# A change to a kernel

A Trainium2 kernel in raw Bass. Each change is traced through the code before it is run; then its result is given, and at the end why.

## The inputs

From the reference program:

~~~python
D_MODEL = 1024
BATCH = 1
SEQ = 256
DEPTH = 2
DEC_BATCH = 8
DEC_SEQ = 8
PAST_LEN = 2048
PAGE_SIZE = 128
A_HEADS = 8
A_HEAD = 64
A_WIDTH = A_HEADS * A_HEAD
LORA_W = 64
LORA_A = 64
LORA_G = 160
SHIFT_W = 3 * A_WIDTH + LORA_W + LORA_A + LORA_G
A_SPLITS = [A_WIDTH, 2 * A_WIDTH, 3 * A_WIDTH, 3 * A_WIDTH + LORA_W, 3 * A_WIDTH + LORA_W + LORA_A]
GN_EPS_A = 64e-5
B_HEADS = 8
B_DK = 64
B_DV = 128
B_QK = B_HEADS * B_DK
B_V = B_HEADS * B_DV
RET_W = 2 * B_QK + 2 * B_V
RET_CHUNK = 128
ROPE_BASE = 10000.0
GN_EPS_B = 1e-5
IN_W = SHIFT_W + RET_W + 2 * D_MODEL
D_FF = -(-8 * D_MODEL // (3 * 256)) * 256
RMS_EPS = 1e-6
kernel_name = 'hybrid_rwkv7_retention_decoder'
_drawn_inputs = setup_inputs
def setup_inputs(seed: int = 0) -> dict:
    key = jax.random.key(seed)
    ks = jax.random.split(key, 32)
    f32 = jnp.float32
    nrm = lambda k, shape, s: jax.random.normal(k, shape, f32) * s
    gain = lambda k, shape: 1.0 + 0.05 * jax.random.normal(k, shape, f32)
    return {
        'x_prompt': nrm(ks[0], (BATCH, SEQ, D_MODEL), 1.0),
        'x_sample': nrm(ks[1], (DEC_BATCH, DEC_SEQ, D_MODEL), 1.0),
        'state_wkv': nrm(ks[2], (DEPTH, DEC_BATCH, A_HEADS, A_HEAD, A_HEAD), 0.1),
        'state_ret': nrm(ks[3], (DEPTH, DEC_BATCH, B_HEADS, B_DK, B_DV), 0.1),
        'state_shift': nrm(ks[4], (DEPTH, DEC_BATCH, SHIFT_W), 1.0),
        'norm_mix_pre': gain(ks[5], (DEPTH, D_MODEL)),
        'w_in': nrm(ks[6], (DEPTH, D_MODEL, IN_W), D_MODEL ** -0.5),
        'mu_shift': jax.random.uniform(ks[7], (DEPTH, SHIFT_W), f32),
        'w0': jax.random.uniform(ks[8], (DEPTH, A_WIDTH), f32, -6.0, 0.0),
        'lora_w_up': nrm(ks[9], (DEPTH, LORA_W, A_WIDTH), 0.5 * LORA_W ** -0.5),
        'a0': nrm(ks[10], (DEPTH, A_WIDTH), 0.3),
        'lora_a_up': nrm(ks[11], (DEPTH, LORA_A, A_WIDTH), 0.5 * LORA_A ** -0.5),
        'lora_g_up': nrm(ks[12], (DEPTH, LORA_G, A_WIDTH), LORA_G ** -0.5),
        'k_k': 0.85 + 0.02 * jax.random.normal(ks[13], (DEPTH, A_WIDTH), f32),
        'k_a': gain(ks[14], (DEPTH, A_WIDTH)),
        'r_k': nrm(ks[15], (DEPTH, A_HEADS, A_HEAD), 0.1),
        'gn_a_gain': gain(ks[16], (DEPTH, A_WIDTH)),
        'gn_a_bias': nrm(ks[17], (DEPTH, A_WIDTH), 0.02),
        'w_out_a': nrm(ks[18], (DEPTH, A_WIDTH, D_MODEL), A_WIDTH ** -0.5),
        'gn_b_gain': gain(ks[19], (DEPTH, B_V)),
        'gn_b_bias': nrm(ks[20], (DEPTH, B_V), 0.02),
        'w_out_b': nrm(ks[21], (DEPTH, B_V, D_MODEL), B_V ** -0.5),
        'w_o': nrm(ks[22], (DEPTH, D_MODEL, D_MODEL), D_MODEL ** -0.5),
        'norm_mix_post': gain(ks[23], (DEPTH, D_MODEL)),
        'norm_ffn_pre': gain(ks[24], (DEPTH, D_MODEL)),
        'w_ffn_gate': nrm(ks[25], (DEPTH, D_MODEL, D_FF), D_MODEL ** -0.5),
        'w_ffn_up': nrm(ks[26], (DEPTH, D_MODEL, D_FF), D_MODEL ** -0.5),
        'w_ffn_down': nrm(ks[27], (DEPTH, D_FF, D_MODEL), D_FF ** -0.5),
        'norm_ffn_post': gain(ks[28], (DEPTH, D_MODEL)),
    }
def setup_inputs(seed=0):
    import zlib
    import numpy as np
    out = dict(_drawn_inputs(seed))
    spreads = {}
    factors = {'gn_a_bias': 3.285, 'gn_b_bias': 2.971}
    for name, (base, spread) in spreads.items():
        noise = np.random.default_rng([zlib.crc32(name.encode()), seed]).standard_normal(out[name].shape)
        drawn = base * np.exp(spread * noise) if base else spread * noise
        out[name] = __import__('jax').numpy.asarray(drawn.astype(out[name].dtype))
    for name, factor in factors.items():
        out[name] = (out[name] * factor).astype(out[name].dtype)
    return out
~~~

## The kernel

This version passes the check below. Parts that the changes do not touch are left out, as marked.

~~~python
import numpy as np
import concourse.bass as bass
from concourse import mybir
from concourse.alu_op_type import AluOpType as ALU
from contextlib import ExitStack
DEPTH, D, KT = 2, 1024, 8
TP, NSEQ, SEQ_S = 256, 8, 8
TS = NSEQ * SEQ_S
T = TP + TS
HP, C = 4, 64
NST = HP + 1
NCHUNK = TP // C
DFF = 2816
FK = DFF // 128
A_W, B_QK, B_V = 512, 512, 1024
SHIFT_W = 1824
ZA = 15
ZW = 1 + TP + NSEQ * (1 + SEQ_S)
T_ZA, T_QK, T_V, T_GATE, T_GAB = 0, 15, 23, 31, 39
T_WOA, T_WOB, T_WO, T_GU, T_DOWN, NT = 55, 59, 67, 75, 119, 141
G_WOA, G_WOB, G_WO, G_GU, G_DOWN, NG = 55, 63, 71, 79, 123, 131
RING, EARLY, OPEN = 3, 6, 5
LN_EXP, SIGMOID, SILU = "natural_log_exp_and_others", "sigmoid_and_others", "silu_and_others"
X_GROUPS = ((0, 1), (1, 2), (2, 4), (4, 6), (6, 8))
FIRST_WEIGHTS = (0, 2, 3)
OPEN_FIRST = [(step - 2 * i, i) for step in range(12) for i in range(3) if 0 <= step - 2 * i < 8]
OPEN_FIRST[6:6] = [("sum", 0), ("sum", 1)]
OPEN_FIRST[11:11] = [("pick", 0)]
OPEN_NEXT = [(k, i) for k in range(4) for i in range(2)] + [(k, 2) for k in range(4)] + [(k, 0) for k in range(4, 8)] \
    + [("sum", 0), ("sum", 1), (4, 1), (5, 1), (6, 1), ("pick", 0), (7, 1)] + [(k, 2) for k in range(4, 8)]
X_GROUP_OF = [i for i, (a, b) in enumerate(X_GROUPS) for _ in range(a, b)]
DECAY = float(np.exp(-0.5))
RMS_EPS, EPS_A, EPS_B = 1e-6, 64e-5, 1e-5
KK_SCALE = 2.0 ** 20
PV = {}
for _n, _w in (("mix_pre", 8), ("mix_post", 8), ("ffn_pre", 8), ("ffn_post", 8), ("mu", ZA), ("w0", 4), ("a0", 4),
               ("k_k", 4), ("k_a", 4), ("r_k", 4), ("gna_g", 4), ("gna_b", 4), ("gnb_g", 8), ("gnb_b", 8)):
    PV[_n] = (sum(w for _, w in PV.values()), _w)
NPV = sum(w for _, w in PV.values())
F_ID, F_BLK, F_PICK, F_ONES, F_I2, F_BD, F_SEQ, F_EPS, NFX = 0, 128, 256, 384, 512, 576, 578, 586, 589
M_X1T, M_X1, M_STRT, M_STR, M_INC, M_LT, M_LOW, M_RST = 0, 64, 128, 256, 384, 512, 576, 832
NMK = M_RST + T
R_D, R_DS, R_DQ, R_DK, R_KE, R_QX, NRC = 0, 2048, 2304, 2816, 2832, 2864, 2928
GAMMA8 = [float((1.0 - 2.0 ** (-5.0 - h)) ** 8) for h in range(8)]
LORA = (0, 4, 1, 5, 2, 6, 3, 7, 8, 9, 10, 11)
ZPLAN = [("za", j) for j in range(6)] + [("act", 0)] + [("za", j) for j in (6, 7)] + [("lora", i) for i in range(4)] + [("za", 8)] \
    + [("lora", i) for i in range(4, 8)] + [("za", 9), ("kk", 0)] + [("lora", i) for i in range(8, 12)] \
# ... lines 48 to 63 stand in the diff
    name = text.rstrip("0123456789")
    ns = [int(t) for t in text[len(name):]]
    return name, ns[0] if len(ns) == 2 else 0, ns[-1]
def on_act(job):
    name, lv, s = job
# ... lines 69 to 76 stand in the diff
SEQ = [("w", 0), ("u", 0), ("ys", 0), ("w", 1), ("u", 1), ("as0", SAMPLE), ("ys", 1), ("w", 2), ("as1", SAMPLE), ("u", 2),
       ("as2", SAMPLE), ("ys", 2), ("as3", SAMPLE), ("w", 3), ("w", SAMPLE), ("u", 3), ("u", SAMPLE), ("ys", 3), ("y", SAMPLE),
       ("s0", SAMPLE), ("s1", SAMPLE), ("s2", SAMPLE), ("s3", SAMPLE)]
V_FIRST = max(j for j, _ in PIECE_AT.values()) + 1
FILL_AFTER = {("w", 0): [("turn", 0)], ("u", 0): [("turn", 1)], ("ys", 0): [("tile", 4)], ("w", 1): [("turn", 2)],
              ("u", 1): [("turn", 3)], ("ys", 1): [("tile", 5)], ("w", 2): [("turn", 4)], ("ys", 2): [("tile", 6)],
              ("as3", SAMPLE): [("turn", 5)], ("w", 3): [("tile", 7)], ("w", SAMPLE): [("turn", 6)], ("u", 3): [("turn", 7)]}
LOWS_AFTER = {("ys", 0): (5, 6), ("ys", 1): (7,), ("ys", 2): (8,), ("w", 3): (9,), ("y", SAMPLE): (10,)}
TAIL = [("gate", 0), ("s", 0), ("mean", 0), ("mean", 1), ("s", 1), ("gate", 1), ("s", 2), ("mean", 2), ("mean", 3), ("gate", 2),
        ("var", 0), ("var", 1), ("s", 3), ("var", 2), ("var", 3)]
BONUS_AFTER = [("as0", SAMPLE), ("as1", SAMPLE), ("as2", SAMPLE), ("as3", SAMPLE)]
TAIL_USES = [n for n in TAIL if n[0] not in ("s", "gate")]
SEQ_AT = {n: i + 1 for i, n in enumerate(SEQ)}
EVAC = [q for n in SEQ if n[0] not in ("as0", "as1", "as2") for q in ([("state", n[1]), n] if n[0] == "ys" else [n])]
EVAC_AT = {n: i + 1 for i, n in enumerate(EVAC)}
OPS_AFTER = {("u", SAMPLE): [("x0", SAMPLE)], ("y", SAMPLE): [("x1", SAMPLE)], ("s0", SAMPLE): [("x2", SAMPLE)],
             ("s1", SAMPLE): [("x3", SAMPLE)]}
OPS = [n for step in SEQ for n in OPS_AFTER.get(step, [])]
OPS_AT = {n: i + 1 for i, n in enumerate(OPS)}
def seq_place(name, c):
    if c == SAMPLE:
        return {"w": (3, 0), "u": (3, 256), "y": (3, 0), "w'": (3, 0), "y'": (3, 256)}[name]
    return {"w": (0, 0), "u": (0, 256), "y": (1, 0), "s": (1, 256), "w'": (5, 0), "s'": (5, 0), "y'": (5, 256)}[name]
BESIDE = {("u", 0): [("y'", 0), ("s'", 0)], ("as0", SAMPLE): [("w'", SAMPLE)], ("as1", SAMPLE): [("y'", SAMPLE)]}
for _c in range(1, NCHUNK):
    BESIDE |= {("ys", _c - 1): [("w'", _c)], ("w", _c): [("s'", _c)], ("u", _c): [("y'", _c)]}
ASIDE = [n for step in SEQ for n in BESIDE.get(step, [])]
ASIDE_AT = {n: i + 1 for i, n in enumerate(ASIDE)}
FILL = (2, 2, 1)
ACT_STEPS, DVE_STEPS, POOL_STEPS = 13, 243, 18
def program(nc, x_t, wts, pvec, lora, shift0, fixed, rmask, trig, rconst, wkv_st, ret_d, ret_t,
            y_t, wkv_p, wkv_s, ret_p, ret_s, shift_o):
    F32, F32R = mybir.dt.float32, mybir.dt.float32r
    ACT = mybir.ActivationFunctionType
    AX = mybir.AxisListType
    ctx = ExitStack()
    with ctx:
        def sb(name, cols, dt=F32):
            return ctx.enter_context(nc.sbuf_tensor(name, [128, cols], dt))
        KB = 1024
        arena_base = -(-nc.sbuf_base // 32) * 32
        sb("arena", 126 * KB // 4 + 8)
        def at(name, kb, cols, dt=F32):
            assert kb * KB + cols * 4 <= 126 * KB
            return nc.alloc_sbuf_tensor_at(name, [128, cols], dt, offset=int(arena_base + kb * KB))
        w_raw = [sb(f"w_raw{i}", 1024) for i in range(RING)]
        w_hi = [sb(f"w_hi{i}", 1024, F32R) for i in range(RING)]
        w_lo = [sb(f"w_lo{i}", 1024, F32R) for i in range(RING)]
        x = sb("x", 8 * T)
        h_hi, h_lo = sb("h_hi", 8 * T + 64, F32R), sb("h_lo", 8 * T + 64, F32R)
        ya_base = -(-nc.sbuf_base // 32) * 32
        ya_hi, ya_lo = sb("ya_hi", 4 * T, F32R), sb("ya_lo", 4 * T, F32R)
# ... lines 129 to 136 left out
        sig, cs, p_in, p_prev, p_inv, a_gate, kk, tmp4 = (at(n, 5 * i, 4 * T) for i, n in enumerate(
            ("sig", "cs", "p_in", "p_prev", "p_inv", "a_gate", "kk", "tmp4")))
        xt, makt, e_sq, m_sq = (at(n, 5 * i, 1280) for i, n in enumerate(("xt", "makt", "e_sq", "m_sq")))
        x_sq, v_st = at("x_sq", 113.75, 1280), at("v_st", 119, 1280)
# ... lines 141 to 143 left out
        ar = at("ar", 60, 2560)
        b_st, k_st = at("b_st", 70, 1280), at("k_st", 75, 1280)
        zs = at("zs", 80, ZA * T)
        mrb, mrk = at("mrb", 83.75, 1280), at("mrk", 88.75, 1280)
# ... lines 148 to 175 left out
        o_pair = [at(f"o_pair{hp}", kb, 2 * T) for hp, kb in enumerate((92, 20, 24, 28))]
# ... lines 177 to 189 left out
        core = [ctx.enter_context(nc.psum_tensor(f"core{i}", [128, 512], F32)) for i in range(5)]
# ... lines 191 to 247 left out
        round_done, = many(len(JOBS), "round_done")
        round_v, = many(len(V_OPS), "round_v")
        round_a, = many(len(A_OPS), "round_a")
# ... lines 251 to 301 left out
        def pairs(t, s, w):
            return t[:, s * 4 * w:(s + 1) * 4 * w].rearrange("p (m c) -> p m c", m=4)
        def step_mats(t, c, w):
            if c == SAMPLE:
                return pairs(t, HP, w)
# ... lines 307 to 329 left out
        def mask(o):
            return bc(mk[:, o:o + C], 1, 4)
        def kind(s, o):
            return o + C * (s == HP)
        def made(layer, op):
            if op in V_AT:
                return round_v(layer, V_AT[op])
            return round_a(layer, A_AT[op])
        def emptied(layer, job):
            name, lv, s = job
            return made(layer, job if on_act(job) else (PARTS.get(name, (name,))[-1], lv, s))
# ... lines 341 to 343 left out
        def round_bank(job):
            return banks[(JOB_AT[job] - 1) % ROUND_BANKS]
        block = ctx.enter_context(nc.Block())
        @block.sync
        def _(sp):
# ... lines 349 to 352 left out
            for i in range(4):
                cols = slice(2 * i * T, (2 * i + 2) * T)
# ... lines 355 to 357 left out
            def swaps(layer):
                sp.wait_ge(*round_v(layer, len(V_OPS)))
# ... lines 360 to 364 left out
            for n in range(len(FIRST_WEIGHTS), DEPTH * NT):
                weights(n)
                if n % NT == T_V + max(LOW_AT.values()) + RING:
                    swaps(n // NT)
            for i, (lo, hi) in enumerate(X_GROUPS):
# ... lines 370 to 373 left out
        def _(pool):
            def plus_one(t, s):
                return pool.tensor_tensor(pairs(t, s, C), pairs(t, s, C), bc(i2, 1, 4), ALU.add)
# ... lines 377 to 381 left out
            for layer in range(DEPTH):
                for op in P_OPS:
                    name, lv, s = op
                    if name == "xt":
                        pool.wait_ge(*made(layer, op))
                        plus_one(xt, s).then_inc(round_p.sem, 1)
                    elif name == "x":
                        pool.wait_ge(*made(layer, op))
                        plus_one(x_sq, s).then_inc(round_p.sem, 1)
                    elif name == "kt":
                        pool.wait_ge(*made(layer, op))
                        for t, o in ((makt, M_STRT), (mrk, M_INC)):
                            ins = pool.tensor_tensor(pairs(t, s, C), pairs(t, s, C), mask(kind(s, o)), ALU.mult)
                        ins.then_inc(round_p.sem, 1)
                    elif name == "p":
                        pool.wait_ge(*made(layer, ("m", 0, s)))
                        if lv >= 3:
                            pool.wait_ge(*round_done(layer, JOB_AT["e", lv - 2, s]))
                        pool.tensor_tensor(pairs(p_sq[lv % 2], s, C), pairs(m_sq, s, C), mask(M_LOW + C * (lv - 1)), ALU.mult)\
                            .then_inc(round_p.sem, 1)
                    else:
                        if name == "k":
                            pool.wait_ge(*b_ready(layer, 1))
                        t, dec = (k_st, k_dec) if name == "k" else (b_st, b_dec)
                        pool.tensor_tensor(by_seq(h4(dec)), by_seq(pairs(t, s, C)),
# ... lines 407 to 432 left out
                for hp in range(HP):
# ... lines 434 to 436 left out
                    elif hp >= 2:
# ... lines 438 to 445 left out
        def _(act):
# ... lines 447 to 458 left out
            made = [0]
            def high_all(upto):
                while made[0] <= min(upto, DEPTH * NT - 1):
                    n = made[0]
# ... lines 463 to 466 left out
                    made[0] += 1
# ... lines 468 to 482 left out
            for layer in range(DEPTH):
# ... lines 484 to 515 left out
                def lora_out(n):
# ... lines 517 to 521 left out
                    elif i < 8:
# ... lines 523 to 560 left out
                for i, slot in enumerate(ROUNDS, 1):
                    for job in map(named, slot.split()):
                        if not on_act(job):
                            continue
                        name, lv, s = job
                        act.wait_ge(*round_done(layer, JOB_AT[job]))
                        if name == "kt":
                            p128 = round_bank(job)[:, :].rearrange("p (m c) -> p m c", m=4)
                            act.activation(pairs(makt, s, C), ar_of(p128, 0), ACT.Copy)
                            act.activation(pairs(mrk, s, C), ar_of(p128, 1), ACT.Copy).then_inc(round_a.sem, 1)
                            continue
                        to = {"vt": pairs(v_st, s, C), "m": pairs(m_sq, s, C), "e": pairs(e_sq, s, C),
                              "tk": pairs(tok, s, 128)[:, :, 0:C], "tb": pairs(tok, s, 128)[:, :, C:2 * C]}[name]
                        act.activation(to, round_bank(job)[:, 0:256].rearrange("p (m c) -> p m c", m=4), ACT.Copy).then_inc(round_a.sem, 1)
                    if i in PIECE_AT and PIECE_AT[i][1][1] == KT:
                        values(T_V + PIECE_AT[i][0])
                def turned_values(h):
# ... lines 578 to 580 left out
                    own = slice(C * (h % 2), C * (h % 2) + C)
                    act.activation(v_sample(h // 2)[own], core[4][own, 256:384], ACT.Copy).then_inc(v_tok_ready.sem, 1)
                def aside(name, c):
# ... lines 584 to 588 left out
                    else:
                        if name == "w'" and 1 < c < SAMPLE:
                            act.wait_ge(*seq_evac(layer, EVAC_AT["w", c - 1]))
                        elif name == "s'" and c:
# ... lines 593 to 597 left out
                for step in SEQ:
                    if step == ("u", 0):
                        act.wait_ge(*aside_done(layer, ASIDE_AT["s'", 0]))
                    for n in BESIDE.get(step, []):
                        aside(*n)
                    for what, i in FILL_AFTER.get(step, []):
# ... lines 604 to 622 left out
                for what, i in TAIL:
                    if what == "gate" and i == 0:
                        gates(T_GATE, T_GATE + 1)
                    elif what == "gate":
                        act.wait_ge(*finished(layer, T_GATE + i))
                        high(T_GATE + i + RING)
                    elif what == "mean":
# ... lines 630 to 632 left out
                    elif what == "var":
# ... lines 634 to 715 left out
        def _(dve):
# ... lines 717 to 733 left out
            for layer in range(DEPTH):
# ... lines 735 to 743 left out
                def norm_add(k, added, lows, after=None):
# ... lines 745 to 757 left out
                    for i, (lo, hi) in enumerate(X_GROUPS):
# ... lines 759 to 807 left out
                    shifted(j)
                    if j == 13:
                        for i in range(HP):
                            dve.wait_ge(*kk_sum(layer, i + 1))
                            dve.tensor_scalar(ch(tmp4, i), core[i][:, 0:T], 1e-24, None, ALU.max).then_inc(kk_max.sem, 1)
                            dve.wait_ge(*kk_max(layer, i + 1))
                dve.tensor_copy(shift_out[:, :].rearrange("p (c s) -> p c s", c=ZA), zcols[:, :, TP::1 + SEQ_S]).then_inc(shift_copied.sem, 1)
                dve.wait_ge(*shift_copied(layer, 1))
                zk, zr, zv = (zs[:, o * T:(o + 4) * T] for o in (3, 7, 11))
                dve.wait_ge(*kk_sq(layer, 1))
                dve.wait_ge(*lora_evac(layer, 8))
                for i in range(HP):
                    link(dve.tensor_scalar(ch(bonus, i), ch(a_gate, i), vec("k_a", i), one_minus_ka[:, i:i + 1], ALU.mult, ALU.add))
                link(dve.tensor_tensor(zk, zk, bonus[:, :], ALU.mult))
                low(layer, T_QK + 3)
                for i in range(HP):
                    dve.scalar_tensor_tensor(ch(bonus, i), ch(zr, i), vec("r_k", i), ch(zk, i), ALU.mult, ALU.mult).then_inc(bonus_in.sem, 1)
                    dve.wait_ge(*bonus_in(layer, i + 1))
                dve.wait_ge(*exp_ready(layer, 1))
                pi4, pp4, pn4 = c4(p_in), c4(p_prev), c4(p_inv)
                link(dve.tensor_copy(chunk_decay[:, :].rearrange("p (h m) -> p h m", h=HP), pi4[:, :, C - 1:TP:C]))
                link(dve.tensor_copy(seq_decay[:, :].rearrange("p (h s) -> p h s", h=HP), pi4[:, :, TP + SEQ_S - 1:T:SEQ_S]))
                def both(out_of, a, b, last=True):
                    for lo, hi, s0, s1 in ((0, TP, 0, HP), (TP, T, HP, NST)):
                        u, v = (t[:, :, lo:hi].rearrange("p h (m c) -> p h m c", c=C) for t in (a, b))
                        ins = dve.tensor_tensor(out_of(s0, s1), u, v, ALU.mult)
                        if s0 == 0 or last:
                            link(ins)
                    return ins
                def in_ar(i):
                    def out(s0, s1):
                        t = ar[:, s0 * 512:s1 * 512].rearrange("p (h m a c) -> p h m a c", a=2, c=C, m=4 if s0 == 0 else 1)
                        return t[:, :, :, i, :]
                    return out
                def in_st(t):
                    return lambda s0, s1: t[:, s0 * 256:s1 * 256].rearrange("p (h m c) -> p h m c", c=C, m=4 if s0 == 0 else 1)
                low(layer, T_QK + 4)
                both(in_ar(1), c4(zr), pi4)
                low(layer, T_QK + 5)
                both(in_st(k_st), c4(zk), pn4, last=False).then_inc(k_ready.sem, 1)
                low(layer, T_QK + 6)
                for i in range(HP):
                    dve.wait_ge(*bonus_sum(layer, i + 1))
                    dve.tensor_tensor(ch(bonus, i), core[i][:, 0:T], ch(zv, i), ALU.mult).then_inc(bonus_out.sem, 1)
                dve.wait_ge(*kk_root(layer, 1))
                link(dve.scalar_tensor_tensor(kk[:, :], kk[:, :], KK_SCALE ** 0.5, tmp4[:, :], ALU.mult, ALU.mult))
                low(layer, T_QK + 7)
                both(in_ar(0), c4(kk), pp4)
                low(layer, T_V)
                link(dve.tensor_tensor(a_gate[:, :], kk[:, :], a_gate[:, :], ALU.mult))
                both(in_st(b_st), c4(a_gate), pn4, last=False).then_inc(b_ready.sem, 1)
                dve.wait_ge(*b_ready(layer, 1))
# ... lines 860 to 866 stand in the diff
                    p128 = round_bank(job)[:, :].rearrange("p (m c) -> p m c", m=4)
                    p64 = round_bank(job)[:, 0:256].rearrange("p (m c) -> p m c", m=4)
                    a_part, r_part = ar_of(p128, 0), ar_of(p128, 1)
                    def masked(dst, src, m):
                        return dve.tensor_tensor(pairs(dst, s, C), src, mask(m), ALU.mult).then_inc(round_v.sem, 1)
# ... lines 872 to 881 stand in the diff
                        t = pairs(xt if name == "dt" else x_sq, s, C)
                        dve.tensor_tensor(t, t, p64, ALU.subtract).then_inc(round_v.sem, 1)
                dve.wait_ge(*round_v(layer, len(V_OPS)))
                def pv64(what, c):
                    b, o = seq_place(what, c)
                    return banks[b][:, o:o + 256].rearrange("p (m c) -> p m c", m=4)
                def spread(h, to, of):
                    return dve.tensor_tensor(to[h % 2][:, :].rearrange("p (s c) -> p s c", s=4), bc(of, 1, 4),
                                             bc(fx[:, F_SEQ:F_SEQ + 4], 2, C), ALU.mult)
                def make(name):
                    h = int(name[1])
                    if h >= 2:
                        spread(h, v_exp, pairs(v_st, HP, C)[:, h, :])
                    return spread(h, u_exp, h4(wu_s)[:, h, :])
                def make_after(step):
                    for name, c in OPS_AFTER.get(step, []):
                        make(name).then_inc(seq_ops.sem, 1)
                def after_step(step):
                    name, c = step
                    dve.wait_ge(*seq_done(layer, SEQ_AT[step]))
                    w, u = (wu_s, wu_s) if c == SAMPLE else (w_st, u_st)
                    if name == "w":
                        if c == 0:
                            dve.tensor_copy(h4(w), pv64("w'", c)).then_inc(seq_evac.sem, 1)
                        else:
                            dve.wait_ge(*aside_evac(layer, ASIDE_AT["w'", c]))
                            dve.tensor_tensor(h4(w), pv64("w", c), h4(w_vs if c == SAMPLE else w_v), ALU.add).then_inc(seq_evac.sem, 1)
                    elif name == "u":
                        dve.tensor_scalar(h4(u), pv64("u", c), -1.0, None, ALU.mult).then_inc(seq_evac.sem, 1)
                        if c == SAMPLE:
                            dve.wait_ge(*seq_evac(layer, EVAC_AT["u", SAMPLE]))
                    elif name == "ys":
                        decay = bc(chunk_decay[:, :].rearrange("p (h m) -> p h m", h=HP)[:, :, c], 2, C)
                        dve.wait_ge(*aside_evac(layer, ASIDE_AT["y'", c]))
                        dve.wait_ge(*aside_evac(layer, ASIDE_AT["s'", c]))
                        if c:
                            link(dve.tensor_tensor(h4(s_st), h4(s_st), h4(s_v), ALU.add))
                            link(dve.tensor_tensor(h4(s_st), h4(s_st), pv64("s", c), ALU.add))
                        else:
                            link(dve.tensor_tensor(h4(s_st), pv64("s", c), h4(s_v), ALU.add))
                        dve.tensor_tensor(h4(s_st), h4(s_st), decay, ALU.mult).then_inc(seq_evac.sem, 1)
                        y = c4(y_a)[:, :, c * C:(c + 1) * C]
                        dve.tensor_tensor(y, y, pv64("y", c), ALU.add).then_inc(seq_evac.sem, 1)
                    elif name == "as3":
                        dve.tensor_copy(asr[:, :], core[2][:, :]).then_inc(seq_evac.sem, 1)
                        for h in range(2):
                            spread(h, v_exp, pairs(v_st, HP, C)[:, h, :])
                    elif name == "y":
                        y = c4(y_a)[:, :, TP:T]
                        dve.wait_ge(*aside_evac(layer, ASIDE_AT["y'", c]))
                        link(dve.tensor_tensor(y, y, ar_of(h4(asr, 128), 1), ALU.add))
                        dve.tensor_tensor(y, y, pv64("y", c), ALU.add).then_inc(seq_evac.sem, 1)
                    elif name in ("s0", "s1", "s2", "s3"):
# ... lines 935 to 937 left out
                        for q in range(2):
                            part = st[:, 256 * q:256 * q + 256]
                            link(dve.tensor_tensor(part, part, of_v[q][:, 0:256], ALU.add))
                            ins = dve.tensor_tensor(part, part, of_u[q][:, 0:256], ALU.add)
# ... lines 942 to 947 left out
                for step in SEQ[:-HP]:
# ... lines 949 to 951 left out
                    for i in LOWS_AFTER.get(step, ()):
# ... lines 953 to 956 left out
                def make_qexp(hp):
                    dve.wait_ge(*rotated(layer, hp + 1))
                    q4 = bc(ch(qk_rot, hp, TP, T).rearrange("p (j t) -> p j t", j=4), 2, 4)
                    m4 = bc(rc_small[:, R_QX - R_DQ:NRC - R_DQ].rearrange("p (a t) -> p a t", a=4), 1, 4)
                    dve.tensor_tensor(q_exp[:, :].rearrange("p (j a t) -> p j a t", j=4, a=4), q4, m4, ALU.mult).then_inc(qexp_ready.sem, 1)
# ... lines 962 to 965 left out
                for what, i in TAIL:
                    if what == "gate":
                        gate(T_GATE + i)
                    elif what == "s":
                        after_step((f"s{i}", SAMPLE))
                    elif what == "mean":
# ... lines 972 to 1013 left out
                for hp in range(HP):
# ... lines 1015 to 1018 left out
                    for par in range(2):
                        d = dmask[:, (2 * hp + par) * TP:(2 * hp + par + 1) * TP]
                        own = slice(C * par, C * par + C)
# ... lines 1022 to 1029 left out
                    for par in range(2):
                        own = slice(C * par, C * par + C)
# ... lines 1032 to 1066 left out
                    for par in range(2):
                        dve.wait_ge(*rett_loaded[par](layer, hp + 1))
                        for q, of in enumerate((slice(0, 256), slice(256, 512))):
# ... lines 1070 to 1124 left out
                made = [T_DOWN + EARLY]
                def lows_down(c):
                    upto = T_DOWN + (FK * (c + 2) - 1) // KT + 3 if c < 6 else NT + c - 4
                    ns = [n for n in range(made[0], upto) if n < NT or layer + 1 < DEPTH]
                    made[0] = max(upto, made[0])
# ... lines 1130 to 1133 left out
        def _(pe):
            pe.wait_ge(fixed_loaded, 16)
            pe.wait_ge(pad_ready, 2)
            for layer in range(DEPTH):
                def mm(out, lhsT, rhs, start=True, stop=True):
                    return pe.matmul(out, lhsT, rhs, start=start, stop=stop)
                def open_bank(g):
                    if g >= G_GU + 7:
                        pe.wait_ge(*evacuated_by(layer, g - 7))
                    elif g >= G_GU:
                        pe.wait_ge(*evacuated_by(layer, G_GU - 1))
                    elif g == T_GATE + 6:
                        pe.wait_ge(*seq_evac(layer, EVAC_AT["s3", SAMPLE]))
                    elif T_V + 2 <= g < T_GATE + 6:
                        pe.wait_ge(*evacuated_by(layer, g - 2))
                    elif g >= OPEN and (V_FIRST or g not in (T_V, T_V + 1)):
# ... lines 1150 to 1153 left out
                def tile(j, blocks, act_hi, act_lo, ready=None, end=tile_used):
                    pe.wait_ge(*low_ready(layer, j))
                    for b, g, k, first, last in blocks:
# ... lines 1157 to 1160 left out
                        for n, (w, which) in enumerate(parts(j, b)):
# ... lines 1162 to 1175 left out
                def x_sum(k, half):
                    pe.wait_ge(*x_squared(layer, (k - 1) * KT + 4 * half + 4))
                    for j in range(4):
                        c = 4 * half + j
                        ins = mm(core[0][32 * j:32 * j + 32, 0:T], ones[:, 0:32], ch(sq8, c), half == 0, half == 1)
                    if half:
# ... lines 1182 to 1185 left out
                def opening(j0, g0, ready, first, order):
                    for k, i in order:
# ... lines 1188 to 1199 left out
                        for n, (w, which) in enumerate(parts(j, k)):
# ... lines 1201 to 1205 left out
                def lora_mm(n):
# ... lines 1207 to 1215 left out
                    elif i < 8:
                        ins = mm(ps, lora_w[64:128, c:c + 128], zs[64:128, 0:T])
                    else:
                        mm(ps, lora_w[:, 512 + c:512 + c + 128], zs[:, T:2 * T], True, False)
                        if n == len(LORA) - 1:
                            for m in range(8, len(LORA)):
                                rows = slice(32 * (LORA[m] - 8), 32 * (LORA[m] - 8) + 32)
# ... lines 1223 to 1225 left out
                for what, i in ZPLAN:
# ... lines 1227 to 1229 left out
                    elif what == "lora":
                        lora_mm(i)
                    elif what == "sum":
                        pe.wait_ge(*kk_sq(layer, 1))
                        pe.wait_ge(*lora_evac(layer, 12))
                        for i in range(HP):
                            mm(core[i][:, 0:T], blk, ch(tmp4, i)).then_inc(kk_sum.sem, 1)
                for j in range(T_QK, T_QK + 5):
                    plain(j, j)
                pe.wait_ge(*kk_max(layer, HP))
                for i in range(HP):
                    pe.wait_ge(*bonus_in(layer, i + 1))
                    mm(core[i][:, 0:T], blk, ch(bonus, i)).then_inc(bonus_sum.sem, 1)
                for j in range(T_QK + 5, T_V):
                    plain(j, j)
                def halves(out, lhsT, rhs, start=True, stop=True):
                    mm(out[0:C], lhsT[0:C], rhs[0:C], start, stop)
                    return mm(out[C:2 * C], lhsT[C:2 * C], rhs[C:2 * C], start, stop)
                def across(out, lhsT, rhs, start=True, stop=True):
                    mm(out[C:2 * C], lhsT[0:C], rhs[0:C], start, stop)
                    return mm(out[0:C], lhsT[C:2 * C], rhs[C:2 * C], start, stop)
                waited = {}
                def need(signal):
                    sem, value = signal
                    if waited.get(sem.name, -1) < value:
                        pe.wait_ge(sem, value)
                        waited[sem.name] = value
                def operands(job):
                    name, lv, s = job
                    if name == "e":
                        need(masked_by_pool(layer, "p", lv, s) if lv else made(layer, ("m", 0, s)))
                        need(made(layer, ("dt", lv - 1, s)) if lv else masked_by_pool(layer, "xt", 0, s))
                    elif name in ("dt", "d"):
                        need(made(layer, ("e", lv, s)))
                        need(made(layer, ("d", lv - 1, s)) if lv else masked_by_pool(layer, "x", 0, s))
                    elif name in ("tk", "tb") and s == HP:
                        need(masked_by_pool(layer, "k" if name == "tk" else "b", 0, s))
                    elif name != "vt":
                        need(b_ready(layer, 1))
                def product(job, m):
                    name, lv, s = job
                    bank = round_bank(job)
                    b128 = slice((4 * s + m) * 128, (4 * s + m + 1) * 128)
                    b64 = slice((4 * s + m) * C, (4 * s + m + 1) * C)
                    of = slice(m * C, (m + 1) * C)
                    ps, ps64 = bank[:, m * 128:(m + 1) * 128], bank[:, of]
                    turned = across if s in FLIP else halves
                    if name == "vt":
                        return across(ps64, stream(zs[:, 11 * T:15 * T], s)[:, m, :], i2)
                    if name == "mt":
                        return halves(ps, b_st[:, b64], ar[:, b128])
                    if name == "kt":
                        return across(ps, k_st[:, b64], ar[:, b128])
                    if name == "tk":
# ... lines 1284 to 1291 stand in the diff
                        return turned(ps64, x_sq[:, b64], e_sq[:, b64])
                    return halves(ps64, e_sq[:, b64], x_sq[:, b64])
                pe.wait_ge(*bonus_out(layer, HP))
                for i, slot in enumerate(ROUNDS, 1):
                    pair = [named(t) for t in slot.split()]
# ... lines 1297 to 1303 stand in the diff
                    for m in range(4):
                        for job in pair:
                            ins = product(job, m)
                            if m == 3:
                                ins.then_inc(round_done.sem, 1)
                    if i in PIECE_AT:
                        piece(T_V + PIECE_AT[i][0], *PIECE_AT[i][1])
                def turn(h):
                    pe.wait_ge(*v_feat(layer, h + 1))
                    if h:
                        pe.wait_ge(*v_tok_ready(layer, h))
                    f = v_f[h % len(v_f)]
                    for b in range(2):
                        pe.transpose(core[4][:, b * 128:(b + 1) * 128], f[:, b * 128:(b + 1) * 128], ident)
                    if h % 2:
                        ins = pe.transpose(core[4][:, 256:384], f[:, TP - TS:T], ident)
                    else:
                        ins = pe.transpose(core[4][0:TS, 256:384], f[:, TP:T], ident)
                    ins.then_inc(v_turned.sem, 1)
                def evac(name, c):
                    pe.wait_ge(*seq_evac(layer, EVAC_AT[name, c]))
                def ops(name, c):
                    pe.wait_ge(*seq_ops(layer, OPS_AT[name, c]))
                def done(ins):
                    ins.then_inc(seq_done.sem, 1)
                if V_FIRST == 0:
                    for b in (dense[0], dense[1]):
                        need(emptied(layer, max((j for j in JOBS if round_bank(j) is b), key=JOB_AT.get)))
                    plain(T_V, T_V)
                need(round_v(layer, len(V_OPS)))
                need(round_a(layer, len(A_OPS)))
                need(round_p(layer, len(P_OPS)))
                for name, c in SEQ:
                    w, u = (wu_s, wu_s) if c == SAMPLE else (w_st, u_st)
                    def mat(t, h, w):
                        return step_mats(t, c, w)[:, h, :]
                    def out(what, h):
                        b, o = seq_place(what, c)
                        return banks[b][:, o + h * C:o + (h + 1) * C]
                    def col(t, h):
                        return t[:, h * C:(h + 1) * C]
                    def beside(h):
                        for what, cc in BESIDE.get((name, c), []):
                            b, o = seq_place(what, cc)
                            ps = banks[b][:, o + h * C:o + (h + 1) * C]
                            if what == "w'":
                                ins = across(ps, step_mats(makt, cc, C)[:, h, :], step_mats(v_st, cc, C)[:, h, :])
                            elif what == "y'":
                                ins = across(ps, step_mats(v_st, cc, C)[:, h, :], step_mats(mrk, cc, C)[:, h, :])
                            else:
                                ins = across(ps, step_mats(tok, cc, 128)[:, h, 0:C], step_mats(v_st, cc, C)[:, h, :])
                            if h == HP - 1:
# ... lines 1356 to 1360 left out
                    if name in ("as0", "as1", "as2", "as3"):
# ... lines 1362 to 1364 left out
                        a3 = mat(ar, h, 128).rearrange("p (a t) -> p a t", a=2)
                        o3 = core[2][:, h * 128:(h + 1) * 128].rearrange("p (a t) -> p a t", a=2)
                        for s in range(NSEQ):
                            toks = slice(s * SEQ_S, (s + 1) * SEQ_S)
                            if s % 2 == 0:
                                beside(s // 2)
                            ins = halves(o3[:, :, toks], col(s0_st, h * NSEQ + s), a3[:, :, toks])
                        done(ins)
                    elif name == "w":
# ... lines 1374 to 1376 left out
                        elif c:
                            evac("ys", c - 1)
                        for h in range(HP):
                            beside(h)
                            if c == SAMPLE:
                                ins = halves(out("w", h), asr[:, h * 128:h * 128 + C], i2)
                            elif c:
                                ins = halves(out("w", h), mat(ar, h, 128)[:, 0:C], col(s_st, h))
                            else:
                                ins = across(out("w'", h), mat(makt, h, C), mat(v_st, h, C))
                        done(ins)
                    elif name == "u":
                        evac("w", c)
                        for h in range(HP):
                            beside(h)
                            ins = halves(out("u", h), mat(xt, h, C), col(w, h))
                        done(ins)
                    elif name in ("ys", "y"):
                        evac("u", c)
                        for h in range(HP):
                            state = c not in (0, SAMPLE)
                            if state:
                                halves(out("y", h), col(s_st, h), mat(ar, h, 128)[:, C:2 * C], True, False)
                            beside(h)
                            ins = halves(out("y", h), col(u, h), mat(mrb, h, C), not state, True)
                        if name == "ys":
                            for h in range(HP):
                                ins = halves(out("s", h), mat(tok, h, 128)[:, C:2 * C], col(u, h))
                        done(ins)
                    for what, i in FILL_AFTER.get((name, c), []):
# ... lines 1407 to 1410 left out
                def sample_state(h):
# ... lines 1412 to 1418 left out
                    for of, keys, spread, crossed in ((of_v, tk[:, 0:C], v_exp, 1), (of_u, tk[:, C:2 * C], u_exp, 0)):
                        for q in range(2):
                            for half in range(2):
                                rows, to = slice(C * half + 32 * q, C * half + 32 * q + 32), C * (half ^ crossed)
# ... lines 1423 to 1456 left out
                for hp in range(HP):
# ... lines 1458 to 1460 left out
                    halves_of = [slice(C * par, C * par + C) for par in range(2)]
                    for par, own in enumerate(halves_of):
                        mm(core[par][:, 0:TP], k[own, 0:128], q[own, 0:TP])
                    for par, own in enumerate(halves_of):
                        mm(core[par][:, TP:384], k[own, 128:TP], q[own, 128:TP])
                    for par, own in enumerate(halves_of):
# ... lines 1467 to 1475 left out
                    for u in range(2):
                        for j in range(4):
                            of = slice((2 * j + u) * 128, (2 * j + u + 1) * 128)
# ... lines 1479 to 1502 left out
                    for q in range(2):
                        for par in range(2):
                            own = slice(C * par + 32 * q, C * par + 32 * q + 32)
# ... lines 1506 to 1512 left out
                for i in range(4):
                    tile(T_WOA + i, [(4 * half + k, G_WOA + 2 * i + half, k, k == 0, k == 3) for half in range(2)
# ... lines 1515 to 1521 left out
                def cycle(n, g, k0, last, act, ready=None):
# ... lines 1523 to 1526 left out
                    for one, k in both:
# ... lines 1528 to 1531 left out
                        for m, (w, which) in enumerate(parts(T_GU + n, 4 * (k - k0) + one)):
# ... lines 1533 to 1548 left out
def constants():
# ... lines 1550 to 1568 left out
    rm[:, M_X1:M_X1 + C] = -own((r == c + 1) & (c % 2 == 0)).astype(f)
    for k, ok in enumerate((np.ones_like(seq), seq)):
        rm[:, M_STRT + C * k:M_STRT + C * (k + 1)] = own((c > r) & ok)
        rm[:, M_STR + C * k:M_STR + C * (k + 1)] = own((c < r) & ok)
        rm[:, M_INC + C * k:M_INC + C * (k + 1)] = own((c >= r) & ok)
    rm[:, M_LT:M_LT + C] = own((c // 2 == r // 2 + 1) & ((r // 2) % 2 == 0))
    for lv in range(1, 5):
        n = 2 << lv
        rm[:, M_LOW + C * (lv - 1):M_LOW + C * lv] = own((r // n == c // n + 1) & ((c // n) % 2 == 0))
# ... lines 1578 to 1590 left out
    for hp in range(HP):
        for par in range(2):
            rows, h, o = slice(par * C, par * C + C), 2 * hp + par, R_DS + hp * TS
# ... lines 1594 to 1606 left out
def layout(v):
# ... lines 1608 to 1631 left out
    pvec = np.concatenate([za(v["mu_shift"][:, None])[:, :, :, 0] if n == "mu" else cols(v[names.get(n, n)]) for n in PV], 2)
# ... lines 1633 to 1662 left out
def kernel(**inputs):
# ... lines 1664 to 1667 left out
    args = {k: nc.dram_tensor(k, a.shape, mybir.dt.from_np(a.dtype), kind="ExternalInput").ap() for k, a in arrays.items()}
    args |= {k: nc.dram_tensor(k, s, mybir.dt.float32, kind="ExternalOutput").ap() for k, s in OUTS.items()}
# ... lines 1670 to 1672 left out
~~~

## The check

Each version is built for the chip and then run in the instruction-level simulator with its race detector on. The run must end, and the outputs must be finite and agree with the reference within bounds. A version can fail by a data race, a semaphore race, a deadlock, NaN or inf, wrong values, a read of memory that it has not written, or a refusal by the build. The simulator fills memory that was never written with NaN and refuses most reads of bytes that still belong to an earlier tile.

## Change 1, to the kernel above

~~~diff
--- before.py
+++ after.py
@@ -48,16 +48,16 @@
     + [("za", j) for j in range(10, 13)] + [("sum", 0)] + [("za", 13), ("za", 14)]
 SAMPLE = NCHUNK
 FLIP = (1, 2, 3)
-ROUNDS = ("vt0", "mt0 mx1", "mt1 mx2", "mt2 mx3", "mt3 kt0", "m0 kt1", "m1 kt2", "m2 kt3", "m3 e01", "mt4 e02", "e00 e03",
-          "m4 kt4", "tb0 dt01", "d01 tk0", "dt00 dt02", "d00 dt03", "d02 e11", "d03 tk1", "e10 e12", "e04 dt11", "dt10 e13",
+ROUNDS = ("mt1 kt0", "mt2 kt1", "mt3 kt2", "mt0 kt3", "m1 vt0", "m2 vt1", "m3 e01", "m0 e02", "mt4 e03", "e00 kt4",
+          "m4 vt2", "tb0 dt01", "d01 tk0", "dt00 dt02", "d00 dt03", "d02 e11", "d03 tk1", "e10 e12", "e04 dt11", "dt10 e13",
           "d10 dt12", "d11 tk2", "d12 dt13", "d13 e21", "e20 e22", "dt04 tk3", "d04 e23", "dt20 dt21", "d20 dt22", "d21 dt23",
-          "d22 tk4", "d23 e31", "e30 e32", "e14 vt1", "dt30 e33", "d30 dt31", "d31 dt32", "d32 dt33", "d33 vt2", "e40 e41",
+          "d22 tk4", "d23 e31", "e30 e32", "e14", "dt30 e33", "d30 dt31", "d31 dt32", "d32 dt33", "d33", "e40 e41",
           "dt14 e42", "tb1 vt3", "dt40 e43", "tb2 dt41", "tb3 dt42", "tb4 vt4", "dt43")
 THIRDS = ((0, 3), (3, 6), (6, 8))
-PIECE_AT = {at: (n // 3, THIRDS[n % 3]) for n, at in enumerate((2, 5, 8, 12, 16, 20, 24, 28, 32, 37, 42, 48))}
-LOW_AT = {10: 1, 18: 2, 30: 3, 42: 4}
+PIECE_AT = {at: (n // 3, THIRDS[n % 3]) for n, at in enumerate((2, 5, 8, 11, 15, 19, 23, 27, 31, 36, 41, 47))}
+LOW_AT = {9: 1, 17: 2, 29: 3, 41: 4}
 ROUND_BANKS = 6
-MASKS = ("xt0", "x1", "xt1", "x2", "xt2", "x3", "xt3", "x0", "p10", "p20", "p11", "p21", "p12", "p22", "p13", "p23", "xt4", "x4",
+MASKS = ("xt1", "xt2", "xt3", "xt0", "x1", "x2", "x3", "x0", "p11", "p21", "p12", "p22", "p13", "p23", "p10", "p20", "xt4", "x4",
          "p14", "k4", "b4", "kt0", "kt1", "p31", "p30", "p32", "p33", "kt2", "p41", "p40", "p42",
          "p43", "kt3", "kt4")
 def named(text):
@@ -69,8 +69,12 @@
     return name in ("vt", "kt", "tk", "tb") or (name == "e" and lv > 0) or (name == "m" and s in FLIP)
 JOBS = [named(t) for slot in ROUNDS for t in slot.split()]
 JOB_AT = {j: i + 1 for i, j in enumerate(JOBS)}
-PARTS = {"mt": ("xt", "mrb"), "m": ("x", "m"), "mx": ("x",)}
-V_OPS = [(part, lv, s) for name, lv, s in JOBS if not on_act((name, lv, s)) for part in PARTS.get(name, (name,))]
+PARTS = {"mt": ("xt", "mrb"), "m": ("x", "m")}
+def parts_of(job):
+    if on_act(job):
+        return ("x",) if job[0] == "m" else ()
+    return PARTS.get(job[0], (job[0],))
+V_OPS = [(part, job[1], job[2]) for job in JOBS for part in parts_of(job)]
 A_OPS = [j for j in JOBS if on_act(j)]
 P_OPS = [named(t) for t in MASKS]
 V_AT, A_AT, P_AT = ({op: i + 1 for i, op in enumerate(ops)} for ops in (V_OPS, A_OPS, P_OPS))
@@ -860,7 +864,7 @@
                 for i, job in ((i, named(t)) for i, slot in enumerate(ROUNDS, 1) for t in slot.split()):
                     if i in LOW_AT and named(ROUNDS[i - 1].split()[0]) == job:
                         low(layer, T_V + LOW_AT[i])
-                    if on_act(job):
+                    if not parts_of(job):
                         continue
                     name, lv, s = job
                     dve.wait_ge(*round_done(layer, JOB_AT[job]))
@@ -872,10 +876,14 @@
                     if name == "mt":
                         masked(xt, a_part, M_X1T)
                         masked(mrb, r_part, kind(s, M_INC))
-                    elif name in ("m", "mx"):
+                    elif name == "m" and s in FLIP:
+                        for half in range(2):
+                            here, there = slice(C * half, C * half + C), slice(C - C * half, 2 * C - C * half)
+                            ins = dve.tensor_tensor(pairs(x_sq, s, C)[there], p64[here], mask(M_X1)[here], ALU.mult)
+                        ins.then_inc(round_v.sem, 1)
+                    elif name == "m":
                         masked(x_sq, p64, M_X1)
-                        if name == "m":
-                            masked(m_sq, p64, kind(s, M_STR))
+                        masked(m_sq, p64, kind(s, M_STR))
                     elif name == "e":
                         masked(e_sq, p64, M_LT)
                     else:
@@ -1284,8 +1292,8 @@
                         return across(ps64, k_dec[:, of] if s == HP else k_st[:, b64], i2)
                     if name == "tb":
                         return halves(ps64, b_dec[:, of] if s == HP else b_st[:, b64], i2)
-                    if name in ("m", "mx"):
-                        return (across if name == "mx" else halves)(ps64, ar[:, b128][:, 0:C], b_st[:, b64])
+                    if name == "m":
+                        return halves(ps64, ar[:, b128][:, 0:C], b_st[:, b64])
                     if name == "e":
                         return turned(ps64, (p_sq[lv % 2] if lv else m_sq)[:, b64], xt[:, b64])
                     if name == "dt":
@@ -1297,7 +1305,10 @@
                     for job in pair:
                         n = JOB_AT[job] - 1
                         if n >= ROUND_BANKS:
-                            need(emptied(layer, JOBS[n - ROUND_BANKS]))
+                            freed = JOBS[n - ROUND_BANKS]
+                            need(emptied(layer, freed))
+                            if freed[0] == "m" and freed[2] in FLIP:
+                                need(made(layer, ("x", 0, freed[2])))
                         elif n == len(core):
                             pe.wait_ge(*evacuated_by(layer, T_V - 1))
                         operands(job)
~~~

### Trace

1. Hunks in order.
- `ROUNDS`: 48 slots become 47, the `mx` jobs go, `vt` and `kt` jobs move.
- `PIECE_AT` and `LOW_AT` shift, and `MASKS` (Pool order) is reordered.
- `parts_of` is new. A flipped `m` job is now served by ACT (`m_sq`) and by DVE (`x_sq`), and `V_OPS` is rebuilt from it.
- The DVE loop skips only jobs without parts. A flipped `m` writes `x_sq` in two half-partition operations that swap halves.
- PE: `m` always uses `halves`. Bank reuse waits for a second signal, `("x", 0, s)`, when the freed job is a flipped `m`.

2. Is every job still present? By rows the slots count 10, 10, 10, 10 and 7, so 47. `vt0`..`vt4` stand in slots 5, 6, 11, 42 and 46. `kt0`..`kt3` are in slots 1 to 4 and `kt4` in 10. `m1 m2 m3 m0 m4` are in 5, 6, 7, 8 and 11. All `mt`, `tk` and `tb` are there. The last `PIECE_AT` key is 47, the last slot, so the twelfth piece is issued.

3. Do the DVE counts match? For `m1`, `parts_of` gives `("x",)`, one entry, and the code increments `round_v` once, after two instructions. For `m0` it gives `("x", "m")` and two `masked` calls. For `vt`, `kt`, `tk`, `tb` and later `e` it gives `()`, and the loop continues. `mt` gives two entries in the order xt, mrb. So `V_AT` and `len(V_OPS)` agree with the increments. `A_OPS` still has the flipped `m` once, matching one ACT copy. The increment sits on the second half-operation; both are neighbours on a strict FIFO engine, so the later completion covers the first.

4. Are the values of `x_sq` the same? Before, `across` placed `lhsT[0:C].T @ rhs[0:C]` on partitions 64..127, then masked there. Now `halves` leaves it on 0..63. With half 0, `here` is 0:64 and `there` is `slice(64, 128)`; with half 1, `here` is 64:128 and `there` is `slice(0, 64)`. The two blocks are swapped just as before. The mask is read at `here` instead of `there`. `M_X1` is built by `own(...)` of `r` and `c`, whose definition is left out; the one mask serves all streams in both orientations, flipped and not, which only makes sense if both halves hold the same pattern.

5. Is that operand form legal? Inputs are one PSUM tensor and one SBUF tensor, both starting at `here`; output is fp32 SBUF at the other half. There is only one SBUF input, so the Vector hang rule about two SBUF inputs in different quadrants does not apply. Only one tensor comes from PSUM. Starts are 0 and 64, with 64 partitions. `[here]` on the three-dimensional view is the same indexing as `v_sample(h // 2)[own]`.

6. Can the bank of a flipped `m` be overwritten early? Numbers: mt1 kt0 mt2 kt1 mt3 kt2 mt0 kt3 m1 vt0 are jobs 1..10, so m1 is n = 8, bank 2. The next user is n = 14, `e01`, since 11 = m2, 12 = vt1, 13 = m3, 14 = e01, 15 = m0. In zero-based terms, n = 14 is m0. It does `need(emptied(m1))`, which is `round_a`, and then `need(made(("x", 0, 1)))`, which is `round_v`. Both readers are covered. m2 (n = 10) is freed at n = 16, and m3 (n = 12) at n = 18, by the same branch. `need` caches by semaphore name, and the values of each signal are monotone, so a skipped wait is already implied.

7. Do ACT and DVE clash on that bank? Both wait on `round_done(layer, JOB_AT["m", 0, 1])` and then read bank 2: ACT copies `[:, 0:256]`, DVE reads `p64`. Nothing orders the two. The Trainium skill's PSUM page says that two engines reading one bank and quadrant together raise `PSUM_COLLISION` on silicon, reads against reads included. Before the change, `mx` had a bank of its own, so this access is new. No bytes are written by either, so there is no read-write or write-write overlap. Whether the detector treats two reads as a conflict is not printed. A comparison in the printed passing code: in step `u` PE writes `y'` to (5, 256) after `evac("w", c)`, and ACT reads `s'` at (5, 0); no printed wait separates them, though lines around `beside` are left out. That points to a check by bytes rather than by bank, but does not prove it.

8. Pool order against PE: does anything wait in a circle? Pool takes xt1, xt2, xt3, xt0, needing slots 1 to 4. Then x1, x2, x3, x0 need m1, m2, m3, m0 in slots 5 to 8. `e01` (slot 7) needs xt1 and the ACT copy of m1; `e02` (8) needs xt2; `e03` (9) needs xt3; `e00` (10) needs xt0: none waits for a later slot. `dt01` (12) needs x1. `e11` (16) needs p11, which follows x0. `e10` (18) needs p10, after p13, which needs m3. xt4 needs mt4 (9) and x4 needs m4 (11), while `e04` is in slot 19. k4 precedes `tk4` (31). p31 waits for `e11` (16) and serves `e31` (32); p30 waits for `e10`. p41, p40, p42 and p43 wait for level-2 `e` jobs, slots 24 to 27, with `e40 e41` at 40. No cycle.

9. Are operands overwritten too soon? `p3` reuses `p_sq[1]` only after the level-1 `e` is done. `e_sq` of stream 1 is rewritten by e11 in slot 16, after dt01 (12) and d01 (13); for stream 0, d00 is slot 15 and e10 slot 18; for stream 2, d02 is 16 and e12 18; for stream 3, d03 is 17 and e13 20. All readers are issued earlier on PE, which completes matmuls in order, and the ACT copy waits for the later job.

10. Does moving `kt0` to slot 1 clobber live memory? `mrk` at 88.75 KB covers chunks 7..10 of `zs` (zr), and `makt` covers `cs`. `mt1` and `kt0` both do `need(b_ready(layer, 1))`, and DVE's uses of zr, in `both(in_ar(1), ...)` and the bonus, precede that increment. zv begins at 93.75 KB, where `mrk` ends, so the later `vt` jobs read intact data. `v_st` at 119 KB is read only after `need(round_a(layer, len(A_OPS)))`.

11. Bank 5 and the weight pieces. The sixth job, kt2 (n = 5), takes `elif n == len(core)` and waits for the evacuation of `T_V - 1`. Pieces close at 8, 19, 31 and 47, where ACT calls `values`. Lows at 9, 17 and 29 precede the first pieces at 11, 19+4 = 23 and 36. The fifth, low 4 at 41, needs the ring slot of tile `T_V + 1`, used by slot 19. Low 3 at 29 needs tile `T_V`, used by slot 8. ACT reaches `values` after its jobs of slots up to that one only. No circular wait is visible; the bodies of `piece`, `low` and `values` are left out.

12. Weighing. Counts, swap, bank release and slot order close. The riskiest new access is DVE's second read of the flipped `m` bank. Its release is closed by `need(made(layer, ("x", 0, freed[2])))`; its concurrency with ACT's read stays open as a bank conflict of two reads, the one way to B. The forecast is a pass, with that reserve.

Verdict before the run: it passes the check (chance of passing: 77 in 100).

### Result

The version failed with a data race.

~~~text
PsumBankConflict: PSUM bank conflict (core 0): Activation READ(core2) and the earlier DVE READ(core2) both use PSUM bank 5, partitions 0-31, and nothing orders them: the earlier instruction is DVE instruction #154 and engine Activation is only synchronized with DVE instructions through #149.
Prior Instruction I-3330 : DVE TensorTensor wait:S[round_done]>=9 out=[dt.float32@x_sq_62_set+82176:[[1280, 64], [1, 256]]] in=[dt.float32@core2_set:[[512, 64], [1, 256]], dt.float32@mk_77_set+64:[[1152, 64], [0, 4], [1, 64]]] op=AluOpType.mult 
Current Instruction I-1225 : ACT Activation wait:S[round_done]>=9 out=[dt.float32@m_sq_61_set+256:[[1280, 128], [1, 256]]] in=[dt.float32@core2_set:[[512, 128], [1, 256]], 0, 1, 0] func=ActivationFunctionType.Copy  update:S[round_a]++1
~~~

## Trying a fix

Step 7 found this pair: `round_done` 9 is `m1`; DVE #154 is the first `x_sq` half, I-1225 the `m_sq` copy, both reading core2 (bank 5). ACT knows DVE only through #149. This repair orders the two reads; `round_v` is used because ACT's `made` is a list.

~~~diff
--- before.py
+++ after.py
@@ -569,4 +569,6 @@
                         name, lv, s = job
                         act.wait_ge(*round_done(layer, JOB_AT[job]))
+                        if name == "m":
+                            act.wait_ge(*round_v(layer, V_AT["x", 0, s]))
                         if name == "kt":
                             p128 = round_bank(job)[:, :].rearrange("p (m c) -> p m c", m=4)
~~~

ACT now copies `m1`, `m2` and `m3` only after both DVE halves, since the counted increment sits on the second half. Up to the `x` of `m3`, DVE in this loop waits only for `round_done` of slots 1 to 7, and ACT empties the earlier `kt` banks first, so no circle appears. No count changes. The remaining risk is a fault hidden by this one, in the moved `kt` and `vt` jobs or in left-out bodies. Chance of passing: 85 in 100.

The patched version passed the check.

The run confirms that ordering the two reads of a flipped `m` clears the conflict and that no hidden fault or deadlock shows in the simulator; the patched version was not run on a chip. The patch cures the fault and covers `m1`, `m2` and `m3`. It gives up the overlap of ACT's `m_sq` copy with DVE's `x_sq` products. The change's job list, slot order and half swap stay.

## Why change 1 failed

The rule comes from the Trainium skill's PSUM page: two engines may not be in one bank and quadrant at once, two reads included, even though no bytes are overwritten. A shared producer wait releases both readers and orders neither against the other.

Before the change a flipped `m` was read by ACT alone, and DVE took `x_sq` from the separate `mx` job in another bank.

A chip would be exposed too: the PSUM page measured ScalarE reads against VectorE reads raising `PSUM_COLLISION` and mostly returning wrong data.

The trace in hindsight. Step 7 reached the exact pair and wrote "Nothing orders the two". It also cited the rule, "reads against reads included". It then leaned towards a pass because "No bytes are written by either", with a detector that compares bytes in mind. Its support was the `y'` and `s'` pair of the passing kernel, where it said itself that lines around `beside` are left out. A pair whose ordering is not fully printed cannot show that bank conflicts go unchecked. The check as printed names a data race without saying whether a bank conflict counts as one, so the text did not settle the detector's rule. The PSUM page's rule and the two waits on `round_done(layer, JOB_AT[job])` did show, before the run, an unordered access that the chip forbids, and that called for a forecast of failure rather than a pass.

Step 12 then ranked a finding with no closing line below a pass. It cited `need(made(layer, ("x", 0, freed[2])))`, which orders the bank's next PE write after DVE's read and says nothing about ACT against DVE.

Step 6 first calls n = 14 `e01`, then corrects itself to `m0`; its bank arithmetic holds. The slot counts of steps 2 and 8 and the addresses of step 10 recount correctly.

To carry over. When a change lets ACT and DVE both read one PSUM result, look for something that orders one read after the other, either a wait of one reader on the other or a chain of waits through other engines, unless the reads lie in different quadrants. A shared producer semaphore and a wait before the bank's reuse do not keep two reads of one bank and quadrant apart.
